# A change to a kernel

A Trainium2 kernel in Tile. Each change is traced through the code before it is run; then its result is given, and at the end why.

## The inputs

From the reference program:

~~~python
D_MODEL = 1024
BATCH = 1
SEQ = 512
DEPTH = 2
N_MIXERS = 2
DN_HEADS = 8
DN_HEAD_DIM = 128
DN_INNER = DN_HEADS * DN_HEAD_DIM
DN_CONV = 4
DN_CHUNK = 64
DN_IN_COLS = 4 * DN_INNER + 2 * DN_HEADS
CV_WIDTH = 31
MEM_LEN = 256
XA_HEADS = 4
XA_HEAD_DIM = D_MODEL // XA_HEADS
D_FF = 4 * D_MODEL
N_DN_LAYERS = (DEPTH + 1) // 2
N_CV_LAYERS = DEPTH // 2
RMS_EPS = 1e-6
LN_EPS = 1e-5
kernel_name = "hybrid_deltanet_conformer_xattn_trunk"
_drawn_inputs = setup_inputs
def setup_inputs(seed: int = 0) -> dict:
    key = jax.random.key(seed)
    ks = jax.random.split(key, 32)
    f32 = jnp.float32
    def nrm(k, shape, scale):
        return jax.random.normal(k, shape, f32) * scale
    def gain(k, shape):
        return 1.0 + 0.02 * jax.random.normal(k, shape, f32)
    dt = jax.random.uniform(ks[6], (N_DN_LAYERS, DN_HEADS), f32, 1e-3, 1e-1)
    return {
        "x": jax.random.normal(ks[0], (BATCH, SEQ, D_MODEL), f32),
        "mem": jax.random.normal(ks[1], (BATCH, MEM_LEN, D_MODEL), f32),
        "dn_norm": gain(ks[2], (N_DN_LAYERS, D_MODEL)),
        "dn_w_in": nrm(ks[3], (N_DN_LAYERS, D_MODEL, DN_IN_COLS), D_MODEL ** -0.5),
        "dn_w_conv": nrm(ks[4], (N_DN_LAYERS, DN_CONV, 3 * DN_INNER), DN_CONV ** -0.5),
        "dn_a_log": jnp.log(jax.random.uniform(ks[5], (N_DN_LAYERS, DN_HEADS), f32, 1.0, 16.0)),
        "dn_dt_bias": dt + jnp.log(-jnp.expm1(-dt)),
        "dn_out_norm": gain(ks[7], (N_DN_LAYERS, DN_HEAD_DIM)),
        "dn_w_out": nrm(ks[8], (N_DN_LAYERS, DN_INNER, D_MODEL), DN_INNER ** -0.5),
        "cv_norm": gain(ks[9], (N_CV_LAYERS, D_MODEL)),
        "cv_w_pw1": nrm(ks[10], (N_CV_LAYERS, D_MODEL, 2 * D_MODEL), D_MODEL ** -0.5),
        "cv_b_pw1": nrm(ks[11], (N_CV_LAYERS, 2 * D_MODEL), 0.02),
        "cv_w_dw": nrm(ks[12], (N_CV_LAYERS, CV_WIDTH, D_MODEL), CV_WIDTH ** -0.5),
        "cv_b_dw": nrm(ks[13], (N_CV_LAYERS, D_MODEL), 0.02),
        "cv_ln_g": gain(ks[14], (N_CV_LAYERS, D_MODEL)),
        "cv_ln_b": nrm(ks[15], (N_CV_LAYERS, D_MODEL), 0.02),
        "cv_w_pw2": nrm(ks[16], (N_CV_LAYERS, D_MODEL, D_MODEL), D_MODEL ** -0.5),
        "cv_b_pw2": nrm(ks[17], (N_CV_LAYERS, D_MODEL), 0.02),
        "xa_norm": gain(ks[18], (DEPTH, D_MODEL)),
        "xa_mem_norm": gain(ks[19], (DEPTH, D_MODEL)),
        "xa_w_q": nrm(ks[20], (DEPTH, D_MODEL, D_MODEL), D_MODEL ** -0.5),
        "xa_w_kv": nrm(ks[21], (DEPTH, D_MODEL, 2 * D_MODEL), D_MODEL ** -0.5),
        "xa_w_o": nrm(ks[22], (DEPTH, D_MODEL, D_MODEL), D_MODEL ** -0.5),
        "mlp_norm": gain(ks[23], (DEPTH, D_MODEL)),
        "mlp_w_up": nrm(ks[24], (DEPTH, D_MODEL, D_FF), D_MODEL ** -0.5),
        "mlp_w_down": nrm(ks[25], (DEPTH, D_FF, D_MODEL), D_FF ** -0.5),
        "final_norm": gain(ks[26], (D_MODEL,)),
    }
def setup_inputs(seed=0):
    import zlib
    import numpy as np
    out = dict(_drawn_inputs(seed))
    spreads = {}
    factors = {'dn_norm': 2.832,
     'dn_out_norm': 4.828,
     'cv_norm': 7.231,
     'cv_b_pw1': 7.209,
     'cv_b_dw': 3.95,
     'cv_ln_g': 6.89,
     'cv_ln_b': 7.95,
     'cv_b_pw2': 4.931,
     'xa_norm': 8.0,
     'xa_mem_norm': 8.0,
     'final_norm': 2.812}
    for name, (base, spread) in spreads.items():
        noise = np.random.default_rng([zlib.crc32(name.encode()), seed]).standard_normal(out[name].shape)
        drawn = base * np.exp(spread * noise) if base else spread * noise
        out[name] = __import__('jax').numpy.asarray(drawn.astype(out[name].dtype))
    for name, factor in factors.items():
        out[name] = (out[name] * factor).astype(out[name].dtype)
    return out
~~~

## The kernel

This version passes the check below. Parts that the changes do not touch are left out, as marked.

~~~python
from contextlib import ExitStack, nullcontext
import concourse.bass as bass
import concourse.tile as tile
from concourse import mybir
from concourse.masks import make_identity
from concourse._compat import with_exitstack
F32 = mybir.dt.float32
F32R = mybir.dt.float32r
AF = mybir.ActivationFunctionType
ALU = mybir.AluOpType
AX = mybir.AxisListType
P = 128
# ... lines 13 to 19 left out
OFF = {n: 8 * i for i, n in enumerate(_VECS)}
# ... lines 21 to 31 left out
def tile_trunk(ctx, tc, xT, memT, x_d, mem_d, prm_d, adt_d, bdw_d, tap_d, fin_d, w_ab, w_kq, w_v, w_z, w_dno, w_pw1, w_pw2,
               w_q, w_k, w_vv, w_o, w_up, w_dn, yT):
# ... lines 34 to 36 left out
    wp = ctx.enter_context(tc.tile_pool(name="wp", bufs=2))
    fsp = ctx.enter_context(tc.tile_pool(name="fsp", bufs=3))
# ... lines 39 to 42 left out
    def nm(s):
        cnt[0] += 1
        return f"{s}_{cnt[0]}"
    def slot(dt=F32, s="u", shape=(P, NT)):
        return up.tile(list(shape), dt, tag="u", name=nm(s))
    def psum(s="ps"):
        return psp.tile([P, NT], F32, tag="ps", name=nm(s))
    def small(n, s="sm"):
        return sp.tile([P, n], F32, tag="sm", name=nm(s))
    def const(shape, s, dt=F32):
        return cp.tile(list(shape), dt, tag=s, name=s)
    def tt(e, o, a, b, op):
        return e.tensor_tensor(out=o, in0=a, in1=b, op=op)
    def stt(o, a, s, b, op0, op1):
        return dve.scalar_tensor_tensor(out=o, in0=a, scalar=s, in1=b, op0=op0, op1=op1)
    def ts(e, o, a, s1, op0, s2=None, op1=None):
        if op1 is None:
# ... lines 60 to 80 left out
    raw0 = wp.tile([P, 1024], F32, tag="raw", name="raw0", bufs=RAWB)
# ... lines 82 to 97 left out
    tri_le = const([P, P], "tri_le")
    pool.affine_select(out=tri_le, in_=ones, pattern=[[1, P]], compare_op=ALU.is_ge, fill=0.0,
                       base=0, channel_multiplier=-1)
    tri_gt = const([P, P], "tri_gt")
    pool.affine_select(out=tri_gt, in_=ones, pattern=[[-1, P]], compare_op=ALU.is_gt, fill=0.0,
                       base=0, channel_multiplier=1)
    piece(act, 1)
    ones_r = const([P, P], "ones_r", F32R)
    pool.tensor_copy(ones_r, ones)
    tri_mid = const([P, P], "tri_mid")
    ts(pool, tri_mid, tri_le, tri_le[:, 63:64], ALU.subtract)
    ind = const([P, 4], "ind")
    headm = const([P, 8], "headm")
    eps_rms = const([P, 1], "eps_rms")
    pool.memset(eps_rms, EPS)
    eps_ln = const([P, 1], "eps_ln")
    pool.memset(eps_ln, LN_EPS)
# ... lines 115 to 121 stand in the diff
        for hf in range(n):
            put(key, hf)
    def plan_kv(layer, lo=0, hi=8):
        for i in range(lo, hi):
            if i < 4:
                plan(("K", layer, i), w_k[layer, i])
            else:
                plan(("V", layer, i - 4), w_vv[layer, i - 4])
    def plan_x(layer):
        for h in range(4):
            plan(("xq", layer, h), w_q[layer, h])
        for h in range(4):
            plan(("xo", layer, h), w_o[layer, h])
    def plan_mlp(layer):
        for kind, g in MLP_ORDER:
# ... lines 137 to 153 stand in the diff
            src = {"k": w_kq[gq * 4 + i], "q": w_kq[gq * 4 + 2 + i], "z": w_z[j], "v": w_v[j]}[kind]
            plan((kind, j), src)
    plan_kv(0)
    for i in range(4):
        plan(("do", i), w_dno[i])
    plan_x(0)
    plan_mlp(0)
    for i in range(8):
        srcs[("pw1", i)] = w_pw1[i]
        srcs[("K", 1, i) if i < 4 else ("V", 1, i - 4)] = w_k[1, i] if i < 4 else w_vv[1, i - 4]
    for kind, i in CONV_SEQ:
        if kind == "p":
            put(("pw1", i // 2), i % 2)
        elif kind == "k":
            put(("K", 1, i // 2) if i < 8 else ("V", 1, i // 2 - 4), i % 2)
    for i in range(4):
        plan(("pw2", i), w_pw2[i])
    plan_x(1)
    plan_mlp7(1)
    ws = {"next": 0, "split": 0, "load": 1, "raw": {0: raw0}, "hl": {}}
    def raw_tile(s="raw"):
        return wp.tile([P, 1024], F32, tag="raw", name=nm(s), bufs=RAWB)
    def wload():
# ... lines 177 to 183 stand in the diff
        ws["split"] += 1
# ... lines 185 to 191 stand in the diff
            ins = [act.copy(h, raw)]
        if u < 4:
            tc.keep_in_program_order(ins[0])
        gp = kind == "pw1" and 2 * i + hf > 6 or j and kind == "K" and i == 1 and hf == 0
        ins.append(tt(pool if gp else dve, lo, raw, h.bitcast(F32), ALU.subtract))
        if not gp:
            ws["ins"] = ins[1]
# ... lines 199 to 204 stand in the diff
        while ws["load"] <= need[min(i + NRAW + 1, len(order) - 1)]:
            wload()
        while ws["split"] < min(i + (NW if i > 2 else (1, 2, 2)[i]), len(order)):
            wsplit()
# ... lines 209 to 242 stand in the diff
        pe.matmul(ps, wh, xl, start=False, stop=False)
        pe.matmul(ps, wl, xh, start=False, stop=last)
    def wk(w, k):
        c = slice(k * P, (k + 1) * P)
        return w[0][:, c], w[1][:, c]
    def proj(w, xs, ps, k0=0, k1=KT, inside=None):
        for k in range(k0, k1):
            mm3(ps, wk(w, k), xs[k], k == 0, k == KT - 1)
            if inside and k in inside:
                inside[k]()
    def halves(key, hf, xs, reg, name, cut=4, inside=None):
        st = {}
        def first():
            st["w"] = wnext(key, hf)
            reg[name] = psum("h")
            proj(st["w"], xs, reg[name], 0, cut)
        return [first, lambda: proj(st["w"], xs, reg[name], cut, 8, inside)]
    def proj_moving(w, hf, q, xs, pss, cs_=None):
        for c, ps in enumerate(pss):
            if cs_ is not None and c not in cs_:
                continue
            cs = slice(c * P, (c + 1) * P)
            for kk in range(2):
                k = q * 4 + hf * 2 + kk
                xh, xl = xs[k]
                s = slice(kk * 512, (kk + 1) * 512)
                pe.matmul(ps, xh[:, cs], w[0][:, s], start=k == 0, stop=False)
                pe.matmul(ps, xh[:, cs], w[1][:, s], start=False, stop=False)
                pe.matmul(ps, xl[:, cs], w[0][:, s], start=False, stop=k == KT - 1)
    def split(src, s):
        h = slot(F32R, s + "h")
        act.copy(h, src)
        lo = slot(F32R, s + "l")
        tt(dve, lo, src, h.bitcast(F32), ALU.subtract)
        return h, lo
    urgent = []
    def run(mains, sides):
        last = max(int(k[0]) for k in sides) + 1
        for i in range(max(len(mains), last)):
            low = ws.get("ins")
            if i < len(mains):
                mains[i]()
            with ExitStack() as stack:
                if low is not None and i > FENCE:
# ... lines 287 to 301 left out
    class Norm:
        def __init__(self, gname):
            self.g, self.acc, self.xs, self.n = gname, None, [], 0
# ... lines 305 to 307 left out
        def parts(self, t, h, pin=lambda i: i):
            xh = slot(F32R, "xh")
            pin(act.activation(xh, h, AF.Copy, scale=pc(self.g, t)))
            xl = slot(F32R, "xl")
            pin(stt(xl, h, pc(self.g, t), xh.bitcast(F32), ALU.mult, ALU.subtract))
            self.xs.append((xh, xl))
        def square(self, h):
# ... lines 315 to 317 left out
            if self.acc is None:
                self.acc = sq
            else:
                tt(dve if self.n == KT else pool, self.acc, self.acc, sq, ALU.add)
            if self.n == KT:
                self.hl = split(self.acc, "sq")
# ... lines 324 to 336 left out
        def spread(self):
# ... lines 338 to 340 left out
            ws["rb"] = act.copy(self.rb, ps2)
            tc.keep_in_program_order(ws["rb"])
# ... lines 343 to 346 left out
    class DeltaNet:
        def __init__(self, norm):
# ... lines 349 to 356 left out
            self.DB, self.fs = {}, {}
            self.S = [None, None]
        def gates_in(self):
            self.ab = slot(s="ab")
            tc.keep_in_program_order(tt(dve, self.ab[0:32, :], self.ps.pop("ab")[0:32, :], self.n.rb[0:32, :], ALU.mult))
            dve.tensor_copy(self.tok, self.n.tok)
        def gates(self):
# ... lines 364 to 401 left out
            stt(spl, lg, -2.0, mx, ALU.mult, ALU.subtract)
# ... lines 403 to 419 left out
        def decay_sums(self):
# ... lines 421 to 423 left out
            act.copy(v, ps[:, 0:P])
            for a in (1, 3):
                rs = slice(32 * a, 32 * a + 32)
                tt(dve, v[rs], ps[rs, 0:P], v[rs].bitcast(F32), ALU.subtract)
# ... lines 428 to 431 left out
        def decay(self, hs):
# ... lines 433 to 438 left out
            for h in hs:
# ... lines 440 to 444 left out
                pool.affine_select(out=c4(dt), in_=c4(dt), pattern=[[0, 4], [1, P]], compare_op=ALU.is_ge, fill=0.0,
                                   base=0, channel_multiplier=-1)
                self.DtM[h] = dt
        def conv_raw(self, ps):
            raw = wp.tile([P, 542], F32, tag="cv", name=nm("cv"), bufs=NCV)
            pool.memset(raw[:, 0:3], 0.0)
            tt(dve, raw[:, 3:515], ps, self.n.rb, ALU.mult)
            return raw
        def conv_taps(self, raw, ti, npool):
            w = [pc("w_conv", ti * 4 + j) for j in range(4)]
            a = slot(s="cva")
            act.activation(a, raw[:, 0:512], AF.Copy, scale=w[0])
            for j in range(1, 4):
                if j <= npool:
                    b = slot(s="cvq")
                    act.activation(b, raw[:, j:j + 512], AF.Copy, scale=w[j])
                    tt(pool, a, a, b, ALU.add)
                else:
                    stt(a, raw[:, j:j + 512], w[j], a, ALU.mult, ALU.add)
            return a
        def silu(self, d, key, pin=False):
            ins = act.activation(d[key], d[key], AF.Silu)
            if pin:
                tc.keep_in_program_order(ins)
        def ev_k(self, h):
            self.M["k", h] = self.conv_raw(self.ps.pop(("k", h)))
        def tap_k(self, h):
            self.KT[h] = self.conv_taps(self.M.pop(("k", h)), 8 + h, CONV_K)
        def ev_q(self, h):
            self.M["q", h] = self.conv_raw(self.ps.pop(("q", h)))
        def tap_q(self, h):
            self.M["q", h] = self.conv_taps(self.M["q", h], h, CONV_Q)
        def k2(self, h):
            hc = slice(h * 4, h * 4 + 4)
# ... lines 479 to 484 left out
            for c in range(4):
                cs = slice(c * P, (c + 1) * P)
# ... lines 487 to 490 left out
            act.copy(kt, ps)
# ... lines 492 to 501 left out
        def q2(self, h):
            hc = slice(h * 4, h * 4 + 4)
            kT, qT = self.KT[h], self.M.pop(("q", h))
            ps = psum("ai")
            for c in range(4):
                cs = slice(c * P, (c + 1) * P)
                pe.matmul(ps[:, cs], kT[:, cs], qT[:, cs], start=True, stop=True)
            ai = self.DtM.pop(h)
# ... lines 510 to 512 left out
        def q3(self, h):
            ps, sq = psum("qt"), slot(s="sqq")
            for c in range(4):
                cs = slice(c * P, (c + 1) * P)
                pe.transpose(ps[:, cs], self.QT[h][:, cs], ident)
            for c in range(4):
                cs = slice(c * P, (c + 1) * P)
# ... lines 520 to 523 left out
        def fs_in(self, h):
            gq, bt, n = h // 4, c4(self.BT[h]), h % 4 * 4
            if gq not in self.DB:
                self.DB[gq] = fsp.tile([P, 1024], F32, tag="fs", name=nm("DB"))
                pool.memset(self.DB[gq], 0.0)
            db = self.DB[gq].rearrange("p (i n) -> p i n", n=32)
            for b in range(4):
                bs = slice(32 * b, 32 * b + 32)
                (dve.tensor_copy if gq else act.copy)(db[bs, :, n:n + 4], bt[bs, :, bs].rearrange("p c i -> p i c"))
        def fs_begin(self, gq):
            X = fsp.tile([P, 1024], F32, tag="fs", name=nm("X"))
            pool.memset(X, 0.0)
            pool.memset(X[:, 0:1024:33], 1.0)
            FT = fsp.tile([P, 1024], F32, tag="fs", name=nm("FT"))
            dve.transpose(out=FT, in_=self.DB.pop(gq))
            self.fs[gq] = FT, X
        def fs_steps(self, gq, j0, j1):
            B3, X3 = [t.rearrange("p (i j) -> p i j", j=32) for t in self.fs[gq]]
            for j in range(j0, min(j1, 31)):
                n, w = 31 - j, j + 1
                tmp = slot(s="fst")
                t3 = tmp[:, 0:n * w].rearrange("p (i j) -> p i j", j=w)
                tt(dve, t3, B3[:, w:32, j:w].to_broadcast([P, n, w]),
                   X3[:, j:w, 0:w].to_broadcast([P, n, w]), ALU.mult)
                tt(dve, X3[:, w:32, 0:w], X3[:, w:32, 0:w], t3, ALU.subtract)
        def fs_end(self, gq):
            t = fsp.tile([P, 1024], F32, tag="fs", name=nm("UB"))
            dve.transpose(out=t, in_=self.fs[gq][-1])
            self.fs[gq] = t.rearrange("p (i n) -> p n i", n=32)
        def mg_pre(self, h):
            u0, bt = slot(s="u0"), self.BT.pop(h)
            pool.memset(u0, 0.0)
            for b in range(4):
                bs = slice(32 * b, 32 * b + 32)
                pool.memset(c4(bt)[bs, :, bs], 0.0)
            self.M[h] = u0, bt
        def mg_a(self, h):
            (u0, bt), n = self.M[h], slice(h % 4 * 4, h % 4 * 4 + 4)
            for b in range(4):
                bs = slice(32 * b, 32 * b + 32)
                (act.copy if b % 2 else dve.tensor_copy)(c4(u0)[bs, :, bs], self.fs[h // 4][bs, n, :])
            x0 = slot(s="x0")
            dve.transpose(out=x0, in_=u0)
            self.M[h] = u0, x0, bt
        def mg_w(self, h):
            u0, x0, bt = self.M[h]
# ... lines 570 to 574 left out
            self.M[h] = u0, u0, w, 1
        def mg_y(self, h):
            u0, y, w, n = self.M[h]
            ps = psum("mg")
            r = 128 - 32 * n
            k = slice(0, 128 if n == 1 else r + 32)
            cs = slice(32 * n, 128)
            for c in range(4):
                pe.matmul(c4(ps)[0:r, c, cs], c4(w)[k, c, 0:r], c4(y)[k, c, cs], start=True, stop=True)
            if n < 3:
                y = slot(s="y")
                act.copy(c4(y)[0:r, :, 32 * n + 32:128], c4(ps)[0:r, :, 32 * n + 32:128])
            tt(dve, c4(u0)[0:r, :, cs], c4(u0)[0:r, :, cs], c4(ps)[0:r, :, cs], ALU.add)
            self.M[h] = u0, y, w, n + 1
        def mg_end(self, h):
            self.mg_y(h)
            self.U[h] = self.M.pop(h)[0]
        def ev_v(self, h):
            self.M["v", h] = self.conv_raw(self.ps.pop(("v", h)))
        def tap_v(self, h):
            self.VT[h] = self.conv_taps(self.M.pop(("v", h)), 16 + h, CONV_V[h])
        def norm_k(self, gq):
            hs = slice(16 * gq, 16 * gq + 16)
# ... lines 598 to 612 left out
        def mm_z(self, gq, u, half):
            q, hf = u // 2, u % 2
            if u == 0 and half == 0:
                self.ps["z"] = [psum("z") for _ in range(4)]
            if half == 0:
                self.M["wz"] = wnext(("z", gq * 2 + q), hf)
            proj_moving(self.M["wz"], hf, q, self.xs, self.ps["z"], (0, 1) if half == 0 else (2, 3))
# ... lines 620 to 624 left out
        def rec(self, gq, c, step):
            cs = slice(c * P, (c + 1) * P)
            hs = [(i, 4 * gq + i, slice(i * P, (i + 1) * P)) for i in range(4)]
            egl = self.egd[:, 0:32]
            M = self.M
            def egt(h):
                return self.egd[:, 64 + 4 * h + c:65 + 4 * h + c]
            if step == 0:
                r = self.VB[gq, c]
                if c > 0:
# ... lines 635 to 638 left out
                    for i, h, isl in hs:
                        urgent.append(stt(r[:, isl], ps[:, isl], egt(h), self.VB[gq, c][:, isl], ALU.mult, ALU.subtract))
# ... lines 641 to 657 left out
            else:
                S0 = self.S[gq]
                if c < 3:
# ... lines 661 to 663 left out
                    S1 = slot(s="S")
# ... lines 665 to 739 left out
        ps = psum("mrs")
# ... lines 741 to 743 left out
    def mem_gain(layer, half):
# ... lines 745 to 747 left out
        for j in (2 * half, 2 * half + 1):
# ... lines 749 to 753 left out
            for i in range(2):
                ks = slice(i * 256, (i + 1) * 256)
                src = mem["m"][j][:, ks]
# ... lines 757 to 761 left out
    def kv_unit(layer, u):
# ... lines 763 to 765 left out
        if u < 8:
            if u % 2 == 0:
                mem["ps"] = psum("K")
            hf = u % 2
# ... lines 770 to 780 left out
        else:
            v = u - 8
            g, q, hf = v // 4, v // 2 % 2, v % 2
# ... lines 784 to 813 left out
        st = {}
# ... lines 815 to 911 left out
        st = {"first": []}
# ... lines 913 to 918 left out
        for kind, g in MLP_ORDER:
# ... lines 920 to 954 left out
    def conformer(norm, hres, nxt):
        xs = norm.xs
        st, xg = {}, {}
        bn = slot(s="bn")
        Y = [[slot(s="cy") for _ in range(2)] for _ in range(4)]
        for y in Y:
            nc.sync.dma_start(out=y[1], in_=bdw_d[512:1024].partition_broadcast(P))
        def pw_mm(m, hf):
            st[m, hf] = psum("pw")
            proj(wnext(("pw1", m), hf), xs, st[m, hf], inside={1: norm.stat} if (m, hf) == (0, 1) else None)
        def pw_ev(m):
            sg = slot(s="sg")
            tt(dve, sg, st.pop((m, 1)), norm.rb, ALU.mult)
            act.activation(sg, sg, AF.Sigmoid, bias=pc("b_pw1", 8 + m))
            a = slot(s="pa")
            tt(dve, a, st.pop((m, 0)), norm.rb, ALU.mult)
            if m == 0:
                x4 = c4(wp.tile([P, 544], F32, tag="cv", name=nm("xp"), bufs=NCV))
# ... lines 973 to 976 left out
            if m < NTAP:
                x7 = fsp.tile([P, 1024], F32, tag="fs", name=nm("x7"))[:, 0:1008].rearrange("p (q t) -> p q t", q=7)
                pool.memset(x7[:, :, 0:10], 0.0)
                stt(x7[:, 3:7, 8:136], c4(a), pc("b_pw1", m), c4(sg), ALU.add, ALU.mult)
                act.copy(x7[:, 0:3, 9:137], x7[:, 4:7, 8:136])
                todo.extend(dve_conv(m, x7))
                return
            x = wp.tile([P, 544], F32, tag="cv", name=nm("xg"), bufs=NCV)
# ... lines 985 to 993 left out
        todo, todo_p, acc = [], [], {}
        first = {"n": [], "moments": []}
        def behind(ins, f, *a):
            if ins is None:
# ... lines 998 to 1000 left out
        def pool_conv(m, x4):
            a = acc[m] = slot(s="ca")
# ... lines 1003 to 1013 left out
        def dve_conv(m, x7):
            def tap(d):
                w, u, e = pc("w_tap", m * 31 + 30 - d), d // 4, d % 4
                src = x7[:, 3 - e:7 - e, 8 - u:136 - u]
                if d == 0:
                    st["ca"] = psum("ca")
                    act.activation(c4(st["ca"]), src, AF.Identity, scale=w, bias=pc("b_dw", m))
                    return
                a = c4(st["ca"])
                first["tap"] = dve.scalar_tensor_tensor(out=a, in0=src, scalar=w, in1=a, op0=ALU.mult, op1=ALU.add)
                if d == 30:
                    acc[m] = slot(s="ca")
                    act.copy(acc[m], st.pop("ca"))
# ... lines 1027 to 1037 left out
            def join():
                assert st["share"] == 30
                first["tap"] = tt(dve, st["ca"], st["ca"], b, ALU.add)
                acc[m] = slot(s="ca")
                act.copy(acc[m], st.pop("ca"))
            todo_p.extend(lambda d=d: tap_p(d) for d in range(n, 31))
            return [lambda d=d: tap(d) for d in range(n)] + [join]
        def taps_pool(n):
            for _ in range(min(len(todo_p), n)):
                todo_p.pop(0)()
        def taps_dve(n):
            for _ in range(min(len(todo), n)):
                todo.pop(0)()
# ... lines 1051 to 1056 left out
        def turn(m):
            ps = psum("cvT")
            for r in range(4):
                pe.transpose(ps[:, r * P:(r + 1) * P], acc[m][:, r * P:(r + 1) * P], ident)
            del acc[m]
            for r in range(4):
                y = ps[:, r * P:(r + 1) * P]
                act.copy(Y[r][m // 4][:, m % 4 * P:m % 4 * P + P], y)
            turned.add(m)
        def conv(m, js):
# ... lines 1067 to 1078 left out
            if js[-1] == 3:
                del TAPS[m], xg[m]
                ps = st.pop(("cv", m)).rearrange("p (j r c) -> p j r c", j=4, r=4)
# ... lines 1082 to 1086 left out
        def ln():
# ... lines 1088 to 1095 left out
            for hf in range(2):
                for r in range(4):
                    y = Y[r][hf]
                    ts(dve, y, y, mv[:, 2 * r:2 * r + 1], ALU.subtract, rs[:, r:r + 1], ALU.mult)
        ss = []
        def ln_out(m):
# ... lines 1102 to 1106 left out
            if m % 2 == 0:
                ss.append(split(a, "ls"))
# ... lines 1109 to 1111 left out
            tt(dve, ll, a, lh.bitcast(F32), ALU.subtract)
            ss.append((lh, ll))
        after = {}
        for i, what in CONV_AFTER:
            after.setdefault(i, []).append(what)
        gate, stack = [], ExitStack()
        for i, (kind, u) in enumerate(CONV_SEQ):
            if kind == "p":
                m, hf = divmod(u, 2)
                pw_mm(m, hf)
                if hf == 1:
# ... lines 1123 to 1129 left out
            taps_pool(2 if kind == "p" else 1)
            for what, m, *js in after.pop(i, ()):
# ... lines 1132 to 1139 left out
            gate = [x for x in (ws["ins"], mem.get("kf")) if x is not None] if i >= 15 else []
        assert not after
        new = []
        for m in range(8):
            ps = psum("pw2")
            proj(wnext(("pw2", m // 2), m % 2), ss, ps)
# ... lines 1146 to 1154 left out
    ws["split"], ws["hl"][0] = 1, hl0
    ws["raw"].pop(0)
    pin = tc.keep_in_program_order
    for i in range(4):
        s = slice(i * 256, (i + 1) * 256)
        pin(act.copy(hl0[0][:, s], raw0[:, s]))
        pin(tt(dve, hl0[1][:, s], raw0[:, s], hl0[0][:, s].bitcast(F32), ALU.subtract))
        for k in (2 * i, 2 * i + 1):
            n0.parts(k, xin[k], pin)
            if k == 0:
                wab3 = wab.rearrange("p (k x) -> p k x", k=KT)
                pin(act.copy(ab3[:, :, 0:16], wab3))
                pin(tt(dve, ab3[:, :, 16:32], wab3, ab3[:, :, 0:16].bitcast(F32), ALU.subtract))
    ss0, xtok = small(4, "ss0"), []
    def x_tok(c):
        t = fsp.tile([P, 1024], F32, tag="fs", name=nm("xt"))
# ... lines 1171 to 1188 left out
    at = {}
    def main(kind, h):
        at[kind, h] = len(mains)
        k2 = (kind, h) == ("k", 2)
        mains.extend(halves((kind, h // 2), h % 2, n0.xs, D.ps, (kind, h), 3 if k2 else 4, {CUT_G: D.gates} if k2 else None))
    def mm_ab():
        w = wnext(("k", 0), 0)
        D.ps["ab"], D.ps["k", 0] = psum("ab"), psum("h")
        for k in range(KT):
            (xh, xl), (wh, wl), ps = n0.xs[k], wk(w, k), D.ps["k", 0]
            ab = D.ps["ab"]
            pe.matmul(ps, wh, xh, start=k == 0, stop=False)
            pe.matmul(ps, wl, xh, start=False, stop=False)
            if k:
                pe.matmul(ab[0:32, :], abp[:, 32 * k:32 * k + 32], xh, start=False, stop=False)
            pe.matmul(ps, wh, xl, start=False, stop=k == KT - 1)
            if k == 0:
                pe.matmul(ab[0:32, :], abp[:, 0:32], xh, start=True, stop=False)
            pe.matmul(ab[0:16, :], abp[:, 32 * k:32 * k + 16], xl, start=False, stop=k == KT - 1)
    mains.extend([mm_ab, lambda: None, lambda: None, lambda: None])
    at["k", 0] = 2
    for kind, gq in DN_ORDER:
        at[kind, "g", gq] = len(mains)
        if kind == "z":
# ... lines 1213 to 1215 left out
        else:
            for h in range(4 * gq, 4 * gq + 4):
                if (kind, h) != ("k", 0):
                    main(kind, h)
    at["kv"] = len(mains)
    for u in range(16):
        mains.append(lambda u=u: kv_unit(0, u))
    S.at(T_STAT + 1, 0, n0.spread)
    S.at(T_STAT + 1, 0, D.gates_in)
    for h in range(8):
        uk = max(at["k", h] + 1, T_STAT + 1)
        uq, uv = at["q", h] + 1, at["v", h] + 1
        for u, ev, t, tap, d, key, lag in ((uk, D.ev_k, TAPK.get(h, uk), D.tap_k, D.KT, h, LAG[0]),
                                           (uq, D.ev_q, TAPQ.get(h, uq), D.tap_q, D.M, ("q", h), LAG[1]),
# ... lines 1230 to 1233 left out
            if (t, rank) == (T_DEC - 1, 5):
                S.at(T_DEC, 3, D.silu, d, key, True)
            else:
                S.at(t + lag, rank + 0.1, D.silu, d, key)
# ... lines 1238 to 1245 left out
    for i, hh in enumerate(([4, 5], [6, 7])):
# ... lines 1247 to 1252 left out
    for gq in range(2):
# ... lines 1254 to 1262 left out
        for i in range(4):
            h = 4 * gq + i
            S.at(f0 + nf - 4 + i, 5, D.mg_pre, h)
            for j, f in enumerate((D.mg_w, D.mg_y, D.mg_y, D.mg_end)):
# ... lines 1267 to 1290 left out
    def do_mm(q, m):
        if m % 2 == 0:
            wdo[0] = wnext(("do", 2 * q + m // 4), m // 2 % 2)
        ps = psum("do")
# ... lines 1295 to 1298 left out
        ps = do_mm(0, m)
# ... lines 1300 to 1304 left out
        mains.append(lambda m=m: do_first(m))
# ... lines 1306 to 1327 left out
    h = xattn(1, n4, h, n5)
    def mlp7(layer, norm, hres):
        xs = norm.xs
        acc, first = {}, []
        gt = []
        def turn(i):
            n, m, c = i // 4, i // 2 % 2, i % 2
            ps, a = psum("hT"), slot(s="acc")
            for j in range(4):
                pe.transpose(ps[:, j * P:(j + 1) * P], hres[4 * m + j][:, n * 256 + c * P:n * 256 + c * P + P], ident)
            act.copy(a, ps)
            acc[n, m, c] = a
        def up_ev(ps):
            t = slot(s="rl")
            stt(t, ps, 0.0, norm.rb, ALU.max, ALU.mult)
            u = slot(s="u2")
            act.activation(u, t, AF.Square)
# ... lines 1345 to 1438 stand in the diff
                w = wnext(("up", layer, g * 4 + i // 2), i % 2)
                ps = psum("up")
                proj(w, xs, ps, inside={1: norm.stat} if (g, i) == (0, 1) else None)
                first.append(ps)
                if (g, i) == (0, 0):
                    continue
# ... lines 1445 to 1453 stand in the diff
                turn(6)
                turn(7)
            if g == 3:
                gt.append(raw_tile("gt"))
                nc.sync.dma_start(out=gt[0], in_=fin_d.partition_broadcast(P))
            dn7(g, ops)
    mlp7(1, n5, h)
NSLOT = 69
# ... lines 1462 to 1472 stand in the diff
FENCE = 9
T_STAT = 5
CUT_G = 5
T_DEC = 13
NW = 3
CONV_K, CONV_Q, CONV_V = 0, 1, (1, 1, 0, 0, 1, 1, 0, 0)
DEC1 = (39, 45)
K2 = (16, 15, 18, 19, 45, 46, 49, 48)
Q2 = (18, 20, 22, 23, 48, 50, 50, 53)
Q3 = (24, 25, 27, 29, 55, 56, 57, 59)
FS = ((22, 9), (52, 8))
MG = (36, 68)
V2 = (10, 9)
MGAIN = 12
ONORM = (74, 88)
HO = 77
REC = (44, 75)
# ... lines 1490 to 1502 left out
CONV_AFTER.sort(key=lambda a: (a[0], "ctdsml".find(a[1][0])))
CONV_AFTER += [(_i, ("o", _m)) for _m, _i in enumerate((29, 29, 30, 30, 30, 31, 31, 31))]
# ... lines 1505 to 1507 left out
def _pack_a(np, w, order=None):
    t = _tiles_a(np, w)
    if order is not None:
# ... lines 1511 to 1533 left out
def _layout(np, i):
# ... lines 1535 to 1554 left out
    r["fin"] = f(i["final_norm"])
# ... lines 1556 to 1570 left out
    r["w_dn"] = np.stack([np.concatenate([(_pack_b if j else _pack_a)(
        np, i["mlp_w_down"][j][g * 1024:(g + 1) * 1024]) for g in range(4)]) for j in range(2)])
    return r
def kernel(**inputs):
# ... lines 1575 to 1579 left out
    args = [nc.dram_tensor(n, a.shape, mybir.dt.from_np(a.dtype), kind="ExternalInput").ap()
            for n, a in arrays.items()]
    args.append(nc.dram_tensor("yT", (512, 1024), F32, kind="ExternalOutput").ap())
# ... lines 1583 to 1585 left out
    y = np.asarray(r.results[0]["yT"]).reshape(4, 128, 1024).transpose(1, 0, 2)
    return np.ascontiguousarray(y).reshape(1, 512, 1024)
~~~

## The check

Each version is built for the chip and then run in the instruction-level simulator with its race detector on. The run must end, and the outputs must be finite and agree with the reference within bounds. A version can fail by a data race, a semaphore race, a deadlock, NaN or inf, wrong values, a read of memory that it has not written, or a refusal by the build. The simulator fills memory that was never written with NaN and refuses most reads of bytes that still belong to an earlier tile. Tile gives a tile its slot at its first write; tiles of one tag take their slots in the order in which the code first writes them, while other ready work may be reordered; a deadlock over slots is found when the kernel is built.

## Change 1, to the kernel above

~~~diff
--- before.py
+++ after.py
@@ -115,7 +115,7 @@
     order, srcs, loads, need = [], {}, [], []
     def put(key, hf, src=None):
         order.append((key, hf))
-        loads.append((srcs[key] if src is None else src)[:, hf * 1024:(hf + 1) * 1024])
+        loads.append([(srcs[key] if src is None else src)[:, hf * 1024:(hf + 1) * 1024]])
         need.append(len(loads) - 1)
     def plan(key, src, n=2):
         srcs[key] = src
@@ -137,17 +137,18 @@
             for i in range(4):
                 plan((kind, layer, g * 4 + i), (w_up if kind == "up" else w_dn)[layer, g * 4 + i])
     base7 = {}
+    def block(layer, g, b, h):
+        return w_dn[layer, g * 4 + BLOCKS7.index(b)][:, h * 1024:(h + 1) * 1024]
     def plan_mlp7(layer):
         for g in range(4):
             for i in range(4):
                 plan(("up", layer, g * 4 + i), w_up[layer, g * 4 + i])
             n = base7[g] = len(loads)
             for b, h in LOADS7:
-                loads.append(w_dn[layer, g * 4 + "11 21 12 22".split().index(b)][:, h * 1024:(h + 1) * 1024])
-            at = {bh: n + i for i, bh in enumerate(LOADS7)}
+                loads.append([block(layer, g, b, h)])
             for u in range(14):
                 order.append((("dn7", g), u))
-                need.append(max([at[bh] for bh in NEEDS7[ORDER7[u // 2][1]](u % 2)] + need[-1:]))
+                need.append(n + NEED7[u])
     for kind, gq in DN_ORDER:
         for i in range(2):
             j = gq * 2 + i
@@ -177,7 +178,7 @@
         u = ws["load"]
         ws["load"] += 1
         raw = raw_tile()
-        nc.sync.dma_start(out=raw, in_=loads[u])
+        nc.sync.dma_start(out=raw, in_=loads[u][0])
         ws["raw"][u] = raw
     def wsplit():
         u = ws["split"]
@@ -185,7 +186,7 @@
         while ws["load"] <= need[u]:
             wload()
         (kind, i, *j), hf = order[u]
-        raw = combos7(i, hf) if kind == "dn7" else ws["raw"].pop(need[u])
+        raw = combos7(1, i, hf) if kind == "dn7" else ws["raw"].pop(need[u])
         h = wp.tile([P, 1024], F32R, tag="wh", name=nm("wh"), bufs=NW)
         lo = wp.tile([P, 1024], F32R, tag="wl", name=nm("wl"), bufs=NW)
         with tc.issue_after(ws["rb"].ins) if u == 4 else nullcontext():
@@ -199,6 +200,8 @@
         if u < 4:
             tc.keep_in_program_order(ins[1])
         ws["hl"][u] = (h, lo)
+        if kind == "dn7":
+            after7(1, i, hf)
     def wnext(key, hf):
         i = ws["next"]
         assert order[i] == (key, hf), (order[i], key, hf)
@@ -209,34 +212,26 @@
         ws["next"] += 1
         return ws["hl"].pop(i)
     T7 = {}
-    def combos7(g, u):
+    def combos7(layer, g, u):
+        name, h = ORDER7[u // 2][1], u % 2
+        if name in ("11", "21", "22"):
+            return ws["raw"][base7[g] + LOADS7.index((name, h))]
+        return T7[h if name != "T3" else ("3", h)]
+    def after7(layer, g, u):
         raw, (name, h) = ws["raw"], (ORDER7[u // 2][1], u % 2)
-        base = base7[g]
-        def b(k):
-            return raw[base + LOADS7.index((k, h))]
-        def fs(s):
-            return fsp.tile([P, 1024], F32, tag="fs", name=nm(s))
+        def b(k, f=raw.get):
+            return f(base7[g] + LOADS7.index((k, h)))
         if name == "11":
-            T7["3", h] = fs("t3")
-            tt(pool, T7["3", h], b("22"), b("12"), ALU.subtract)
-            T7["2", h] = fs("t2") if h == 0 else raw_tile("t2")
-            tt(pool, T7["2", h], T7["3", h], b("11"), ALU.add)
-            return b("11")
-        if name == "T1":
-            t = raw.pop(base + LOADS7.index(("12", h)))
-            tt(dve, t, t, raw.pop(base + LOADS7.index(("11", h))), ALU.subtract)
-            return t
-        if name == "T2":
-            return T7["2", h]
-        if name == "22":
-            return raw.pop(base + LOADS7.index(("22", h)))
-        if name == "T3":
-            return T7.pop(("3", h))
-        if name == "21":
-            t = b("21")
-            tt(pool, T7["2", h], t, T7["2", h], ALU.subtract)
-            return raw.pop(base + LOADS7.index(("21", h)))
-        return T7.pop(("2", h))
+            T7["3", h] = fsp.tile([P, 1024], F32, tag="fs", name=nm("t3"))
+            tt(dve, T7["3", h], b("12"), b("22"), ALU.add)
+        elif name == "T3":
+            T7[h] = b("12", raw.pop)
+            tt(dve, T7[h], T7[h], b("11", raw.pop), ALU.add)
+        elif name == "21":
+            tt(dve, T7[h], T7[h], b("22"), ALU.add)
+        elif name == "22":
+            b("22", raw.pop)
+            tt(dve, T7[h], T7[h], b("21", raw.pop), ALU.add)
     def mm3(ps, wk, xk, first, last):
         (wh, wl), (xh, xl) = wk, xk
         pe.matmul(ps, wh, xh, start=first, stop=False)
@@ -1345,94 +1340,105 @@
             return u
         def pair(t):
             return [t[0][:, 0:256], t[1][:, 0:256]], [t[0][:, 256:512], t[1][:, 256:512]]
-        def operands(u0, u1):
-            o = {}
-            a11, a21, a12, a22 = u0[:, 0:256], u0[:, 256:512], u1[:, 0:256], u1[:, 256:512]
-            x, y = slot(s="s12"), slot(s="s34")
-            tt(pool, x[:, 0:256], a21, a22, ALU.add)
-            tt(pool, x[:, 256:512], x[:, 0:256], a11, ALU.subtract)
-            tt(pool, y[:, 256:512], a12, x[:, 256:512], ALU.subtract)
-            tt(pool, y[:, 0:256], a11, a21, ALU.subtract)
+        def early(o, u0):
+            tt(dve, u0[:, 256:512], u0[:, 256:512], u0[:, 0:256], ALU.subtract)
+            o["11"], o["R3"] = pair(split(u0, "a"))
+        def late(o, u0, u1):
+            x, y, r = slot(s="s12"), slot(s="s4"), slot(F32R, "s4")
+            tt(dve, x[:, 256:512], u1[:, 256:512], u0[:, 256:512], ALU.subtract)
+            tt(dve, x[:, 0:256], u0[:, 0:256], x[:, 256:512], ALU.subtract)
+            o["S1"], o["R2"] = pair(split(x, "s"))
             o["12"], o["22"] = pair(split(u1, "a"))
-            o["S1"], o["S2"] = pair(split(x, "s"))
-            o["S3"], o["S4"] = pair(split(y, "s"))
-            return o
-        def plain(u0):
-            t = slot(F32R, "a11")
-            act.copy(t[:, 0:256], u0[:, 0:256])
-            tt(dve, t[:, 256:512], u0[:, 0:256], t[:, 0:256].bitcast(F32), ALU.subtract)
-            return [t[:, 0:256], t[:, 256:512]]
+            tt(dve, y[:, 0:256], u1[:, 0:256], x[:, 256:512], ALU.subtract)
+            act.copy(r[:, 0:256], y[:, 0:256])
+            tt(dve, r[:, 256:512], y[:, 0:256], r[:, 0:256].bitcast(F32), ALU.subtract)
+            o["S4"] = [r[:, 0:256], r[:, 256:512]]
         def dn7(g, ops):
-            bank, st = {}, {}
+            bank = {}
+            def part(left, w, ps, c, h, opens):
+                for kk in range(2):
+                    k, s = 2 * h + kk, slice(kk * 512, kk * 512 + 512)
+                    xh, xl = [t[:, c * P:(c + 1) * P] for t in ops[k][left]]
+                    pe.matmul(ps, xh, w[0][:, s], start=opens and k == 0, stop=False, skip_group_check=True)
+                    pe.matmul(ps, xl, w[0][:, s], start=False, stop=False, skip_group_check=True)
+                    pe.matmul(ps, xh, w[1][:, s], start=False, stop=k == 3, skip_group_check=True)
             def product(i):
-                left, _, key, opens = ORDER7[i]
+                left, right, key, opens = ORDER7[i]
                 if opens:
                     bank[key] = [psum("dn") for _ in range(2)]
-                for h in range(2):
-                    w = wnext(("dn7", g), 2 * i + h)
-                    for c in range(2):
-                        ps = bank[key][c]
-                        for kk in range(2):
-                            k, s = 2 * h + kk, slice(kk * 512, kk * 512 + 512)
-                            xh, xl = [t[:, c * P:(c + 1) * P] for t in ops[k][left]]
-                            pe.matmul(ps, xh, w[0][:, s], start=opens and k == 0, stop=False, skip_group_check=True)
-                            pe.matmul(ps, xl, w[0][:, s], start=False, stop=False, skip_group_check=True)
-                            pe.matmul(ps, xh, w[1][:, s], start=False, stop=k == 3, skip_group_check=True)
-                        if h == 1:
-                            after(i + 1, c, ps)
-            def added(e, a, b, s):
-                t = slot(s=s)
-                tt(e, t, a, b, ALU.add)
-                return t
-            def done(n, m, c, ps, other):
-                acc[n, m, c] = added(dve, ps, other, "acc")
-                if g == 3:
-                    final(n, m, c)
-            def after(i, c, ps):
-                if i == 1:
-                    t1 = slot(s="t1")
-                    act.copy(t1, ps)
-                    st["12", c] = added(pool, t1, acc[0, 1, c], "v12")
-                    st["t1", c] = t1
-                elif i == 2:
-                    t5 = slot(s="t5")
-                    act.copy(t5, ps)
-                    t = added(pool, t5, acc[1, 1, c], "v22")
-                    st["22", c] = added(pool, t, st["t1", c], "w22")
-                elif i == 3:
-                    st["12", c] = added(dve, ps, st["12", c], "u2")
-                    st["21", c] = added(pool, st["t1", c], acc[1, 0, c], "v21")
-                elif i == 4:
-                    done(0, 1, c, ps, st["12", c])
-                elif i == 5:
-                    done(1, 1, c, ps, st["22", c])
-                elif i == 6:
-                    done(0, 0, c, ps, acc[0, 0, c])
+                ws_ = [wnext(("dn7", g), 2 * i)]
+                if (g, i) == (3, 6):
+                    ws_.append(wnext(("dn7", g), 13))
+                    todo = [(0, 0), (0, 1), (1, 0), (1, 1)]
                 else:
-                    done(1, 0, c, ps, st["21", c])
+                    todo = [(0, 0), (1, 0), (0, 1), (1, 1)]
+                for c, h in todo:
+                    if h == len(ws_):
+                        ws_.append(wnext(("dn7", g), 2 * i + 1))
+                    part(left, ws_[h], bank[key][c], c, h, opens)
+                    if h == 1:
+                        evict(right, c, bank[key][c])
+            def into(key, c, ps, op=ALU.add):
+                k = key + (c,)
+                if k not in acc:
+                    acc[k] = slot(s="acc")
+                    act.copy(acc[k], ps)
+                else:
+                    tt(dve, acc[k], acc[k], ps, op)
+                return acc[k]
+            def evict(right, c, ps):
+                last = g == 3
+                if right == "11":
+                    m = into(("m",), c, ps)
+                    if last:
+                        into((0, 0), c, m)
+                        into(("b",), c, m, ALU.subtract)
+                elif right == "T3":
+                    into((0, 1), c, ps, ALU.subtract)
+                elif right == "T1":
+                    into((1, 1), c, ps)
+                elif right == "21":
+                    into((0, 0), c, ps)
+                    if last:
+                        final(0, 0, c, True)
+                elif right == "T2":
+                    b = into(("b",), c, ps)
+                    if last:
+                        into((1, 1), c, b)
+                        final(1, 1, c, True)
+                        into((0, 1), c, b)
+                        into((1, 0), c, b, ALU.subtract)
+                elif right == "22":
+                    into((0, 1), c, ps)
+                    if last:
+                        final(0, 1, c, False)
+                else:
+                    into((1, 0), c, ps)
+                    if last:
+                        final(1, 0, c, False)
             for i in range(7):
                 product(i)
         fin = {}
-        def final(n, m, c):
+        def final(n, m, c, opens):
             x = acc[n, m, c]
             rows = slice(n * 256 + c * P, n * 256 + c * P + P)
             gs = slice(m * 512, m * 512 + 512)
             ss = small(1)
             act.activation(slot(s="fq"), x, AF.Square, accum_out=ss)
-            if m == 1:
+            if opens:
                 b, y = small(1), slot(s="y")
                 ts(dve, b, ss, 1.0 / 1024, ALU.mult, EPS, ALU.add)
                 tt(dve, y, x, gt[0][:, gs], ALU.mult)
-                fin[n, c] = y, b
+                fin[n, c] = y, b, slice(m * 512, m * 512 + 512)
                 return
-            y1, b = fin.pop((n, c))
+            y1, b, gs1 = fin.pop((n, c))
             sd, rc, y = small(1), small(1), slot(s="y")
             act.activation(sd, ss, AF.Sqrt, bias=b, scale=1.0 / 1024)
             dve.reciprocal(rc, sd)
             act.activation(y1, y1, AF.Copy, scale=rc)
             stt(y, x, rc, gt[0][:, gs], ALU.mult, ALU.mult)
-            (act if (n, c) == (1, 1) else nc.sync).dma_start(out=yT[rows, 512:1024], in_=y1)
-            nc.sync.dma_start(out=yT[rows, 0:512], in_=y)
+            (act if (n, c) == (1, 1) else nc.sync).dma_start(out=yT[rows, gs1], in_=y1)
+            nc.sync.dma_start(out=yT[rows, gs], in_=y)
         for g in range(4):
             ops, us = [{} for _ in range(4)], []
             for i in range(8):
@@ -1445,9 +1451,9 @@
                 while first:
                     us.append(up_ev(first.pop(0)))
                     if len(us) % 2:
-                        ops[len(us) // 2]["11"] = plain(us[-1])
+                        early(ops[len(us) // 2], us[-1])
                     else:
-                        ops[len(us) // 2 - 1].update(operands(us[-2], us[-1]))
+                        late(ops[len(us) // 2 - 1], us[-2], us[-1])
                 if g == 0 and i > 1:
                     turn(i - 2)
             if g == 0:
@@ -1462,11 +1468,11 @@
 NCV = 6
 NRAW = 3
 RAWB = 6
+BLOCKS7 = ["11", "21", "12", "22"]
 LOADS7 = [(_b, _h) for _h in range(2) for _b in ("11", "12", "22")] + [("21", 0), ("21", 1)]
-ORDER7 = [("11", "11", "a", True), ("S1", "T1", "c", True), ("S2", "T2", "b", True), ("S4", "22", "c", False),
-          ("S3", "T3", "b", False), ("12", "21", "a", False), ("22", "T4", "b", False)]
-NEEDS7 = {"11": lambda h: [("11", h), ("12", h), ("22", h)], "T1": lambda h: [], "T2": lambda h: [], "22": lambda h: [],
-          "T3": lambda h: [], "21": lambda h: [("21", h)], "T4": lambda h: []}
+NEED7 = (2, 5, 5, 5, 5, 5, 6) + (7,) * 7
+ORDER7 = [("11", "11", "a", True), ("R3", "T3", "b", True), ("S1", "T1", "c", True), ("12", "21", "d", True),
+          ("R2", "T2", "b", False), ("S4", "22", "c", False), ("22", "T4", "e", True)]
 DN_ORDER = (("k", 0), ("q", 0), ("z", 0), ("v", 0), ("k", 1), ("q", 1), ("z", 1), ("v", 1))
 LAG = (0, 0, 1)
 WARM = 9
~~~

### Trace

1. Hunks in order.
- `put`: each `loads` entry becomes a one-element list.
- `block`, `plan_mlp7`: `need` for dn7 comes from `n + NEED7[u]`, and there are still eight loads per g.
- `wload`: reads `loads[u][0]`.
- `wsplit`: calls `combos7(1, i, hf)`, then after the split `after7(1, i, hf)`.
- `combos7`/`after7`: new right-hand combinations. T3 uses tag "fs"; T1, T2 and T4 are built in place in the raw tile of block 12; block 11 is popped after T3; blocks 22 and 21 are popped after "22".
- `early`/`late`: new left operands, tag "u".
- `dn7`: new bank keys a to e, new part order, eviction straight into `acc`, plus new sums `("m",c)` and `("b",c)`.
- `final`: an `opens` flag and column slices.
- `ops` construction: `early` and `late` are called.
- Constants: `BLOCKS7`, `NEED7`, `ORDER7`; `RAWB = 6` stays as context.

2. Load indexing. `loads.append([block(...)])` and `loads[u][0]` agree, and `put` wraps its entry too. `LOADS7` gives offsets 0..5 = 11,12,22 for h=0, then 11,12,22 for h=1, then 6 = 21 h0 and 7 = 21 h1. `NEED7` has 7+7 = 14 entries, matching `range(14)`. Unit 0 needs 2, units 1 to 5 need 5, unit 6 (right "21", h0) needs 6, unit 7 needs 7. Each named block is loaded before its unit by these numbers.

3. Algebra, right side. After "11": T3 = b12+b22. After "T3": `T7[h]` = b12+b11 = T1. After "21": T1+b22 = T2. After "22": T2+b21 = T4. Each follows the split that reads the previous value, because `after7` stands at the end of `wsplit`. `combos7` returns `T7[h]` for T1, T2 and T4 at units 4/5, 8/9 and 12/13, each after its update.

4. Algebra, left side. `early` puts R3 = a21−a11 into `u0[:, 256:512]`. `late` then forms R2 = a22−a21+a11, S1 = a11−R2 = a21−a22, S4 = a12−R2.
- C11 = a11b11 + a12b21, from "11" (through m) and "21".
- b = R3T3 + R2T2 − a11b11 expands to a22(b11+b12+b22) − a21b11.
- C22 = S1T1 + b = a21b12 + a22b22.
- C12 = −R3T3 + b + S1T1 + S4b22 = a11b12 + a12b22.
- C21 = a22T4 − b = a22b21 + a21b11.
All four are right, so wrong values do not come from the identity.

5. `into`. At g=0 the keys ("m",c) and ("b",c) are absent and get `act.copy`; at g=3 "11" the subtraction finds ("b",c) present from g=0..2. The residual keys (n,m,c) are written by `turn(0..7)` before `dn7(0, ops)`. The DVE operations have one PSUM input each, which the Trainium skill's PSUM page permits.

6. Banks. Bank b opens at product 1 and continues at 4 with `opens` False; c opens at 2, continues at 5. `start` is true only at k==0 of an opening product, and every tile is a full [128,512] fp32 bank, so the bits that `start` clears belong to the same group (the PSUM page's zero region is one bank). Six tiles are live at product 3 (b, c, d), no more than a, b, c in the old order. Closed.

7. Weight tiles. In the usual order h=1 takes its tile after both h=0 parts, so the tile for unit i+2 reuses a slot whose readers are already written. For (3,6) both tiles are taken at once, but the order ends there and no further split is needed. Closed.

8. Raw tiles, g=0..2. Tag "raw" has `bufs=RAWB`, 6. Loads n..n+5 fill all six. Splitting unit 2 gives `T7[0] = b("12", raw.pop)` and the add pops 11 h0, freeing one slot; unit 3 frees 11 h1. Loads n+6 and n+7 take those. Live at unit 7: T7[0], T7[1], 22 h0, 22 h1, 21 h0, 21 h1 = 6. Exactly full, and it works: unit 10 pops 22 h0 and 21 h0.

9. Raw tiles, g=3. Unchanged code before `dn7(3, ops)` does `gt.append(raw_tile("gt"))` and a DMA into it. Does it come before loads n+6 and n+7? `wnext` loads up to `need[i + NRAW + 1]`, that is i+4. At the last up unit, i+4 is dn7 unit 3, needing n+5. So n..n+5 are written first, then gt, then n+6 at `wnext` of unit 2 and n+7 at `wnext` of unit 3. First writes in one tag keep that order, so gt must have its slot before 21 h0 and 21 h1.

10. Count for g=3. Six slots hold 11,12,22 twice. Unit 2's `after7` frees 11 h0: gt takes it. Unit 3's frees 11 h1: load n+6 (21 h0) takes it. Load n+7 (21 h1) now faces T7[0], T7[1], 22 h0, 22 h1, gt and 21 h0. Which frees first?
- 22 h0 and 21 h0: popped and last read at unit 10, `elif name == "22"`. 22 h1: unit 11.
- T7[0], T7[1]: last read by the splits of units 12 and 13.
- gt: read in `final` by `gt[0][:, gs]`, up to product 6.
None is freed before unit 10.

11. Can unit 10 go ahead of unit 7? Unit 7's split reads 21 h1 (`combos7` returns that raw tile), so it waits for load n+7. Its "wh" tile must be first written before those of units 8, 9 and 10, as one tag keeps code order with `NW` 3. Also, the add that last reads 21 h0 writes T7[0], which the split of unit 8 must read first, and unit 8's "wh" tile comes after unit 7's. So unit 10 waits on unit 7, unit 7 on load n+7, load n+7 on a slot that unit 10 frees. The cycle is closed.

12. Did the old version escape? There T1's split released both 12 and 11 at units 2 and 3, and the survivors were 22 twice, T2 h1, gt and 21 twice: 6, with 22 itself popped at units 6 and 7. The new one holds 7 because block 12's tiles live on as T1/T2/T4 while 22 stays until units 10 and 11.

13. Remaining places. T3 uses two of the three "fs" slots. In `final`, (0,0) and (1,1) open and (0,1), (1,0) pop by the same n, with the opener's columns saved. The growth of tag "u" against `NSLOT = 69` cannot be formed, since lines are left out; it is not needed.

14. Forecast: the arithmetic holds, but in the last group seven raw tiles must be live at once in six slots, on every schedule. The slot cycle around load n+7 is expected to be found as a deadlock when the kernel is built, before any value is computed.

Verdict before the run: it deadlocks (chance of passing: 4 in 100).

### Result

The version deadlocked.

~~~text
DeadlockException: Deadlock detected!
Tile raw_2562_12590 (needed by I-12591, InstDMACopy from kernel.py::181) is waiting for a slot of tag 'raw' of pool 'wp' (bufs=6); all of that tag's slots are held by gt_2550_12526, raw_2505_12338, raw_2506_12340, raw_2515_12382, raw_2516_12384, raw_2559_12572.
If the tiles on a line above must be live at the same time, raise bufs= for their tag or give some of them another tag.
  line 1589, in kernel: with tile.TileContext(nc) as tc:
~~~

## Trying a fix

Steps 9 to 11 found this fault: load n+7 is raw_2562_12590, and gt_2550_12526 holds one of the six slots that the message lists. The five raw holders are T7[0], T7[1], both blocks 22 and block 21 h0. A repair must give gt a slot outside tag "raw".

~~~diff
--- before.py
+++ after.py
@@ -1461,5 +1461,5 @@
                 turn(7)
             if g == 3:
-                gt.append(raw_tile("gt"))
+                gt.append(fsp.tile([P, 1024], F32, tag="fs", name=nm("gt")))
                 nc.sync.dma_start(out=gt[0], in_=fin_d.partition_broadcast(P))
             dn7(g, ops)
~~~

Without gt, tag "raw" peaks at six in every group, as it already does for g=0..2. Tag "fs" has three slots: both t3 tiles are written before gt in code order, so gt makes three, and nothing printed takes one later. The version before the change also held t3 twice and t2 there, so no space is added. The remaining risk is a fault hidden behind the deadlock: tag "u" during the final sums, or the bounds on the new arithmetic. Chance of passing: 87 in 100.

The patched version passed the check.

The run confirms that the build finishes and the check passes with gt in the third slot of "fs"; the patched version was not run on a chip. The patch cures the fault for the check. It keeps all of the change and adds no slot; it gives up the slot of "fs" that was free in the last group. No other printed line needs the same mend. The sentence before the patch that a repair must give `gt` a slot outside tag "raw" is too strict: the message also offers a higher `bufs=`, and another of the seven tiles could have been given another tag. Neither was run.

## Why change 1 failed

The deciding rule comes from the check's description: tiles of one tag are first written in code order. A tile written earlier in the code therefore cannot give way to a later load, and no schedule can avoid the seventh live tile.

Before the change, one of the two tiles behind `return T7["2", h]` stood in "fs" and only the other in "raw", and the tiles of blocks 11 and 12 both had their last use in units 2 and 3, where T1 was formed and split. That left room for the same `gt` line in tag "raw".

On a chip. The build stops while the instructions are being ordered, so no program exists and nothing reaches a chip.

The trace in hindsight. The forecast was right. Steps 9 to 11 decided it, and the message's holders are those counted in step 10.

Step 5 is false in a detail: "The DVE operations have one PSUM input each". The `into` calls that are given `m` or `b` read SBUF only, so they have none; those given `ps` have one.

Step 13 left the growth of tag "u" open because it rested on left-out lines. The pass of the patched version settles it, and bears out the algebra of steps 3 and 4 within the check's bounds.

To carry over. When a change keeps a loaded tile alive as an in-place accumulator, recount the live tiles of its tag in every group, including a one-off tile such as `gt` that joins only in the last, and check that the first release does not wait on the next load.
